# A change to a kernel

A Trainium2 kernel in Tile for eight cores. Each change is traced through the code before it is run; then its result is given, and at the end why.

## The inputs

From the reference program:

~~~python
D_MODEL = 2048
BATCH = 1
SEQ = 256
DEPTH = 2
N_A = DEPTH // 2
N_B = DEPTH - N_A
N_META = 16
CONV_WIDTH = 3
HEAD_DIM = 128
N_HEADS = D_MODEL // HEAD_DIM
D_FF = ((8 * D_MODEL // 3 + 255) // 256) * 256
BLOCK = 128
PAD = BLOCK - N_META
EPS = 1e-6
NEG = -1e30
kernel_name = "yoco_shortconv_forgetting_attn_meta"
_drawn_inputs = setup_float32
def setup_float32(seed: int = 0) -> dict:
    key = jax.random.key(0)
    ks = jax.random.split(key, 24)
    D, F, H, Dh = D_MODEL, D_FF, N_HEADS, HEAD_DIM
    nrm = lambda k, shape, s: jax.random.normal(k, shape, jnp.float32) * s
    gain = lambda k, shape: 1.0 + nrm(k, shape, 0.02)
    out_s = 0.5 / math.sqrt(DEPTH)
    return {
        "x": nrm(ks[0], (BATCH, SEQ, D), 1.0),
        "meta": nrm(ks[1], (N_META, D), 1.0),
        "a_norm": gain(ks[2], (N_A, D)),
        "a_w_in": nrm(ks[3], (N_A, D, 3 * D), D ** -0.5),
        "a_conv": nrm(ks[4], (N_A, CONV_WIDTH, D), CONV_WIDTH ** -0.5),
        "a_w_out": nrm(ks[5], (N_A, D, D), D ** -0.5 * out_s),
        "kv_norm": gain(ks[6], (D,)),
        "w_kv": nrm(ks[7], (D, 2 * H * Dh), D ** -0.5),
        "k_norm": gain(ks[8], (Dh,)),
        "w_f": nrm(ks[9], (D, H), D ** -0.5),
        "b_f": 3.0 + nrm(ks[10], (H,), 0.5),
        "b_norm": gain(ks[11], (N_B, D)),
        "b_w_q": nrm(ks[12], (N_B, D, H * Dh), D ** -0.5),
        "b_q_norm": gain(ks[13], (N_B, Dh)),
        "b_w_o": nrm(ks[14], (N_B, H * Dh, D), D ** -0.5 * out_s),
        "ffn_norm": gain(ks[15], (DEPTH, D)),
        "ffn_w_gu": nrm(ks[16], (DEPTH, D, 2 * F), D ** -0.5),
        "ffn_w_down": nrm(ks[17], (DEPTH, F, D), F ** -0.5 * out_s),
    }
def setup_float32(seed=0):
    import zlib
    import numpy as np
    out = dict(_drawn_inputs(seed))
    spreads = {}
    factors = {'a_norm': 4.59,
     'kv_norm': 47.873,
     'k_norm': 53.11,
     'w_f': 3.758,
     'b_norm': 59.705,
     'b_q_norm': 56.218,
     'ffn_norm': 26.143,
     'b_f': 28.552}
    for name, (base, spread) in spreads.items():
        noise = np.random.default_rng([zlib.crc32(name.encode()), seed]).standard_normal(out[name].shape)
        drawn = base * np.exp(spread * noise) if base else spread * noise
        out[name] = __import__('jax').numpy.asarray(drawn.astype(out[name].dtype))
    for name, factor in factors.items():
        out[name] = (out[name] * factor).astype(out[name].dtype)
    return out
def setup_inputs():
    return {k: jnp.asarray(v).astype(jnp.bfloat16) for k, v in setup_float32(0).items()}
~~~

## The kernel

This version passes the check below.

~~~python
import contextlib
import math
import concourse.bass as bass
from concourse import mybir
BF, F16, F32 = mybir.dt.bfloat16, mybir.dt.float16, mybir.dt.float32
ACT = mybir.ActivationFunctionType
ALU = mybir.AluOpType
AX = mybir.AxisListType
SYNC = mybir.DependencyInfo(mybir.DependencyClass.Sync, mybir.DependencyReason.DATA)
NOSYNC = mybir.DependencyInfo(mybir.DependencyClass.NoSync, mybir.DependencyReason.DATA)
ORDER = (3, 4, 0, 1, 2)
GROUPS = [list(range(8))]
MESH = ("core_a", "core_b", "hbm")
D, L, S, FF = 2048, 272, 256, 5632
FC = FF // 8
EPS = 1e-6
NEG = -1e30
HS = 8
GS = 5
AS = 6
RS2 = 4
def input_shard_spec():
    return {
        "a_conv": (None, None, MESH),
        "a_w_out": (None, None, MESH),
        "w_f": (None, MESH),
        "b_f": (MESH,),
        "b_w_q": (None, None, MESH),
        "b_w_o": (None, None, MESH),
        "ffn_norm": (None, MESH),
        "ffn_w_down": (None, None, MESH),
    }
def kernel(tc, ins, outs):
    nc = tc.nc
    out = outs[0]
    V, A, P, T, SP = nc.vector, nc.scalar, nc.gpsimd, nc.tensor, nc.sync
    with contextlib.ExitStack() as es:
        es.enter_context(tc.manual_schedule(engines={mybir.EngineType.PE, mybir.EngineType.SP, mybir.EngineType.DVE, mybir.EngineType.Activation}))
        const = es.enter_context(tc.sbuf_pool(name="const", bufs=1))
        wp = es.enter_context(tc.sbuf_pool(name="wp", bufs=1))
        agp = es.enter_context(tc.sbuf_pool(name="agp", bufs=1))
        res = es.enter_context(tc.sbuf_pool(name="res", bufs=1))
        tmp = es.enter_context(tc.sbuf_pool(name="tmp", bufs=2))
        ps = es.enter_context(tc.psum_pool(name="ps", bufs=1))
        def mm_ps(name):
            return ps.tile([128, 512], F32, name=name, tag="mm", bufs=6)
        def aux_ps(name, dt=F32, n=512):
            return ps.tile([128, n], dt, name=name, tag="aux", bufs=2)
        last_silu = []
        def lnexp_tables():
            i = A.preload_act_table_set("natural_log_exp_and_others")
            if last_silu:
                tc.add_manual_dep(i.ins, last_silu[-1].ins.name, NOSYNC, reason="table order")
            return i
        xt = [wp.tile([128, D], BF, name=f"xt{t}", tag=f"wd{t}") for t in range(2)]
        mt = wp.tile([16, D], BF, name="mt", tag="wd2")
        rows0 = const.tile([16, 128], BF, name="rows0")
        A.dma_start(out=rows0[:], in_=ins["a_norm"][0].rearrange("(k p) -> k p", p=128))
        A.dma_start(out=mt[:], in_=ins["meta"][:, :])
        tab = lnexp_tables()
        def load_x(q):
            for t in range(2):
                SP.dma_start(out=xt[t][:, 512 * q : 512 * q + 512], in_=ins["x"][0, 128 * t : 128 * t + 128, 512 * q : 512 * q + 512])
        load_x(0)
        pid = nc.sync.partition_id()
        load_x(1)
        issued, gate = [], []
        def hold(op):
            gate.append(op)
        def load(t, src, pieces=1):
            n = t.shape[1]
            for i in range(pieces):
                lo, hi = n * i // pieces, n * (i + 1) // pieces
                d = SP.dma_start(out=t[:, lo:hi], in_=src[:, lo:hi])
                if len(issued) >= 4:
                    tc.add_manual_dep(d.ins, issued[-4].ins.name, SYNC, reason="loads in flight")
                while gate:
                    tc.add_manual_dep(d.ins, gate.pop().ins.name, SYNC, reason="exchange first")
                issued.append(d)
        def w256(name):
            return wp.tile([128, 8, 256], BF, name=name, tag="w256", bufs=10)
        def load256(src, name, off=None, flat=False):
            v = src.rearrange("(a r p) c -> p a r c" if flat else "(r a p) c -> p a r c", r=8, a=2)
            r = []
            for a in range(2):
                t = w256(f"{name}{a}")
                load(t[:], v[:, a] if off is None else v[:, a, :, bass.ds(off, 256)], 2)
                r.append(t)
            return r
        COLS = ((384, 256), (0, 384))
        gus, downs = [{}, {}], [{}, {}]
        def load_gum(l):
            v = ins["ffn_w_gu"][l].rearrange("(r a p) c -> p a r c", r=8, a=2)
            for a in range(2):
                t = gus[l]["m", a] = wp.tile([128, 8, 128], BF, name=f"gum{l}{a}", tag=f"gum{a}")
                for x in range(2):
                    load(t[:, :, 64 * x : 64 * x + 64], v[:, a, :, bass.ds(pid * FC + (x * FF + 640), 64)])
        def load_gu(l, gi, a, parts=(0, 1)):
            v = ins["ffn_w_gu"][l].rearrange("(r a p) c -> p a r c", r=8, a=2)
            c0, cw = COLS[gi]
            if 0 in parts:
                gus[l][gi, a] = wp.tile([128, 8, 2, cw], BF, name=f"gu{l}{gi}{a}", tag=f"gu{gi}{a}")
            t = gus[l][gi, a]
            for x in parts:
                load(t[:, :, x, :], v[:, a, :, bass.ds(pid * FC + (x * FF + c0), cw)], 2 + gi)
        def load_downm(l):
            m = downs[l]["m"] = wp.tile([128, 4, 256], BF, name=f"wdm{l}", tag="wdm")
            vm = ins["ffn_w_down"][l].rearrange("(j b q) c -> b q j c", b=2, q=FC)
            for b in range(2):
                load(m[b * 64 : b * 64 + 64], vm[b, 640:704])
        def load_down(l, k):
            v = ins["ffn_w_down"][l].rearrange("(r q) c -> q r c", q=FC)
            t = downs[l][k] = wp.tile([128, 8, 256], BF, name=f"wd{l}{k}", tag=f"wd{k}")
            load(t[:], v[128 * ORDER[k] : 128 * ORDER[k] + 128], 2)
        wide = const.tile([128, 512], BF, name="wide")
        V.memset(wide[:], 1.0)
        def keep_warm(n):
            p = mm_ps("warm")
            for _ in range(n):
                T.matmul(p[:], wide[:, 0:128], wide[:], start=True, stop=True)
        keep_warm(7)
        idf = const.tile([128, 128], F32, name="idf")
        V.memset(idf[:], 1.0)
        P.affine_select(idf[:], idf[:], [[-1, 128]], ALU.is_equal, 0.0, base=0, channel_multiplier=1)
        idb = const.tile([128, 128], BF, name="idb")
        V.tensor_copy(idb[:], idf[:])
        ones = const.tile([128, 128], BF, name="ones")
        V.memset(ones[:], 1.0)
        ones32 = const.tile([128, 128], F32, name="ones32")
        V.memset(ones32[:], 1.0)
        zrow = const.tile([2, L], F32, name="zrow")
        P.memset(zrow[:], 0.0)
        def cvec(val, name):
            t = const.tile([128, 1], F32, name=name)
            V.memset(t[:], val)
            return t
        eps_c = cvec(EPS, "eps_c")
        rs2_c = cvec(RS2 * math.log(2.0), "rs2_c")
        hs_c = cvec(HS * math.log(2.0), "hs_c")
        hn_c = cvec(EPS * EPS * 4.0**-RS2, "hn_c")
        hn8 = const.tile([8, 128], BF, name="hn8")
        V.memset(hn8[:], 128.0 / D * 4.0**-RS2)
        qs_c = cvec(-0.5 * math.log(128.0), "qs_c")
        u_pad = [res.tile([128, 2 + L], F32, name=f"u{a}") for a in range(2)]
        for a in range(2):
            V.memset(u_pad[a][:, 0:2], 0.0)
        def ag_tile(name, n=L, dt=F16):
            return agp.tile([128, 8, n], dt, name=name, tag="ag", bufs=6)
        def stat_tiles(name, n):
            return (
                agp.tile([8, 2, n], BF, name=f"{name}_all", tag="st", bufs=2),
                agp.tile([1, 2, n], BF, name=f"{name}_row", tag="str", bufs=2),
            )
        def stat_row(sqs, row, n, warm):
            p = aux_ps("stat_ps")
            for a in range(2):
                if warm:
                    keep_warm(4)
                T.matmul(p[0:1, :n], ones[:, 0:1], sqs[a], start=a == 0, stop=a == 1)
            A.copy(row[:, 0, :], p[0:1, :n])
            V.tensor_sub(row[:, 1, :], p[0:1, :n], row[:, 0, :])
            if warm:
                keep_warm(3)
        def send(cc, k, dst, src):
            inc = cc.remote_dma_broadcast_einops(dst, src, remote_sem=cc.sems[k], repeat="R p f -> S p R f")
            cc.wait_inc(cc.sems[k], inc, acquire=[dst])
        def send_rows(cc, k, dst, src):
            inc = cc.remote_dma_broadcast_einops(dst, src, remote_sem=cc.sems[k], repeat="R p t f -> S (R p) t f")
            cc.wait_inc(cc.sems[k], inc, acquire=[dst])
        def rsqrt(dst, src, n, mean, bias=None, dep=None):
            t = tmp.tile([128, L], F32, name="lnt", tag="fc")
            i = A.activation(t[:, :n], src, ACT.Ln, bias=eps_c[:], scale=1.0 / mean)
            if dep is not None:
                tc.add_manual_dep(i.ins, dep.ins.name, NOSYNC, reason="table order")
            A.activation(dst, t[:, :n], ACT.Exp, bias=0.0 if bias is None else bias[:], scale=-0.5)
        def rs_tile(st, n, name, bias=None, dep=None):
            p = aux_ps("rs_ps")
            for t in range(2):
                T.matmul(p[:, :n], ones[0:8, :], st[:, t, :], start=t == 0, stop=t == 1)
            r = tmp.tile([128, L], F32, name=name, tag="rs")
            rsqrt(r[:, :n], p[:, :n], n, D, bias, dep)
            return r
        def half_mm(p, w, col, rhs, a, n, off=0, first=None, last=None):
            first = a == 0 if first is None else first
            last = a == 1 if last is None else last
            for r in range(8):
                T.matmul(p[:, :n], w[a][:, r, col : col + 128], rhs[a][:, r, off : off + n], start=first and r == 0, stop=last and r == 7)
        w_in = ins["a_w_in"][0]
        wc = [w256("wc0"), w256("wc1")]
        for q in range(4):
            v = w_in[512 * q : 512 * q + 512, bass.ds(pid * 256 + D, 256)].rearrange("(r p) c -> p r c", p=128)
            load(wc[q // 2][:, 4 * (q % 2) : 4 * (q % 2) + 4], v)
            if q == 0:
                load_x(2)
                load_x(3)
        rows = const.tile([44, 128], BF, name="rows")
        SP.dma_start(out=rows[0:6, :], in_=ins["a_conv"][0].rearrange("j (a p) -> (j a) p", p=128))
        SP.dma_start(out=rows[6:10, :], in_=ins["ffn_norm"].rearrange("l (a p) -> (l a) p", p=128))
        SP.dma_start(out=rows[10:26, :], in_=ins["kv_norm"].rearrange("(k p) -> k p", p=128))
        SP.dma_start(out=rows[26:42, :], in_=ins["b_norm"][0].rearrange("(k p) -> k p", p=128))
        SP.dma_start(out=rows[42:43, :], in_=ins["k_norm"][:].unsqueeze(0))
        SP.dma_start(out=rows[43:44, :], in_=ins["b_q_norm"][0].unsqueeze(0))
        wh = load256(w_in, "wh", pid * 256 + 2 * D, True)
        xs = const.tile([128, 2, 256], BF, name="xs")
        hs = const.tile([16, 256], BF, name="hs")
        SP.dma_start(out=xs[:], in_=ins["x"][0, :, bass.ds(pid * 256, 256)].rearrange("(t p) c -> p t c", p=128))
        SP.dma_start(out=hs[:], in_=ins["meta"][:, bass.ds(pid * 256, 256)])
        wb = load256(w_in, "wb", pid * 256, True)
        wo1 = load256(ins["a_w_out"][0], "wo1")
        load_gum(0)
        a_ps = aux_ps("a_ps", BF, 1024)
        T.transpose(a_ps[:, 0:16], rows0[:], idb[0:16, 0:16])
        an = const.tile([128, 16], F32, name="an")
        V.tensor_copy(an[:], a_ps[:, 0:16])
        xa = [ag_tile(f"xa{i}") for i in range(2)]
        pc = [mm_ps("pc0"), mm_ps("pc1")]
        ss = const.tile([128, 3, 2], F32, name="ss")
        junk = wp.tile([128, 2, 1024], BF, name="junk", tag="wd3")
        def in_mm(p, w, m, k):
            i, r = k // 8, k % 8
            T.matmul(p[:, :L], w[i][:, r, 128 * m : 128 * m + 128], xa[i][:, r, :], start=k == 0, stop=k == 15)
        m_ps = aux_ps("m_ps", BF, 1024)
        for k in range(16):
            T.transpose(m_ps[:, 16 * k : 16 * k + 16], mt[:, 128 * k : 128 * k + 128], idb[0:16, 0:16])
        for i in range(2):
            V.tensor_mul(
                xa[i][:, :, 0:16],
                m_ps[:, 128 * i : 128 * i + 128].rearrange("p (k t) -> p k t", t=16),
                an[:, 8 * i : 8 * i + 8].unsqueeze(2).to_broadcast([128, 8, 16]),
            )
        for r in range(10):
            if r < 8:
                xT = ps.tile([128, 2, 512], BF, name="xT", tag="mm", bufs=6)
                for a in range(2):
                    c = slice(128 * (2 * r + a), 128 * (2 * r + a) + 128)
                    for t in range(2):
                        T.transpose(xT[:, a, 128 * t : 128 * t + 128], xt[t][:, c], idb[:])
                k = 2 * r
                V.tensor_scalar_mul(xa[k // 8][:, k % 8, 16:], xT[:, 0, :S], an[:, k : k + 1])
                A.mul(xa[k // 8][:, k % 8 + 1, 16:], xT[:, 1, :S], an[:, k + 1 : k + 2])
                if r in (1, 5):
                    i = r // 4
                    A.activation(junk[0:16, 0], mt[:, 1024 * i : 1024 * i + 1024], ACT.Square, accum_out=ss[0:16, 2, i : i + 1])
                if r in (3, 6):
                    i = r // 4
                    c = slice(1024 * i, 1024 * i + 1024)
                    A.activation(junk[:, 0], xt[0][:, c], ACT.Square, accum_out=ss[:, 0, i : i + 1])
                    V.scalar_tensor_tensor(junk[:, 1], xt[1][:, c], 1.0, xt[1][:, c], ALU.mult, ALU.mult, accum_out=ss[:, 1, i : i + 1])
            if r >= 2:
                for k in (2 * r - 4, 2 * r - 3):
                    for m in range(2):
                        in_mm(pc[m], wc, m, k)
        ga = [ag_tile(f"ga{a}") for a in range(2)]
        hog = [None, None]
        with tc.collective(replica_groups=GROUPS, shared_outs=[ga[0][:], ga[1][:]], sems=2) as cc:
            ph = [mm_ps("ph0"), mm_ps("ph1")]
            for k in range(16):
                in_mm(ph[0], wh, 0, k)
            V.tensor_add(ss[:, 0:2, 0], ss[:, 0:2, 0], ss[:, 0:2, 1])
            V.tensor_add(ss[0:16, 2, 0:1], ss[0:16, 2, 0:1], ss[0:16, 2, 1:2])
            rs_ps = aux_ps("rs_ps")
            for t in range(2):
                d = tmp.tile([128, 128], F32, name="d", tag="fa")
                V.tensor_scalar_mul(d[:], idf[:], ss[:, t, 0:1])
                T.matmul(rs_ps[:, 16 + 128 * t : 144 + 128 * t], ones32[:], d[:], start=True, stop=True)
            d = tmp.tile([16, 16], F32, name="dm", tag="z0", bufs=1)
            V.tensor_scalar_mul(d[:], idf[0:16, 0:16], ss[0:16, 2, 0:1])
            T.matmul(rs_ps[:, 0:16], ones32[0:16, :], d[:], start=True, stop=True)
            lnt = tmp.tile([128, L], F32, name="lnt", tag="fc")
            A.activation(lnt[:], rs_ps[:, :L], ACT.Ln, bias=eps_c[:], scale=1.0 / D)
            rsq = tmp.tile([128, L], F32, name="rsq", tag="fb")
            A.activation(rsq[:], lnt[:], ACT.Exp, scale=-1.0)
            rs = tmp.tile([128, L], F32, name="rs0", tag="rs")
            A.activation(rs[:], lnt[:], ACT.Exp, scale=-0.5)
            vecs_ps = aux_ps("vecs_ps", BF, 1024)
            T.transpose(vecs_ps[:, 0:44], rows[:], idb[0:44, 0:44])
            vec = const.tile([128, 44], F32, name="vec")
            V.tensor_copy(vec[:], vecs_ps[:, 0:44])
            convw = const.tile([128, 6], F32, name="convw")
            V.tensor_scalar_mul(convw[:], vec[:, 0:6], 2.0**-GS)
            ffng = const.tile([128, 4], F32, name="ffng")
            V.tensor_scalar_mul(ffng[:], vec[:, 6:10], 2.0**-HS)
            ffns = const.tile([128, 4], F32, name="ffns")
            V.tensor_scalar_mul(ffns[:], vec[:, 6:10], 2.0 ** (GS - HS))
            for k in range(16):
                in_mm(ph[1], wh, 1, k)
            cvs = [tmp.tile([128, L], F32, name=f"cv{m}", tag="fc") for m in range(2)]
            crs = [tmp.tile([128, L], F32, name=f"c{m}", tag="fa") for m in range(2)]
            for m in range(2):
                V.tensor_mul(crs[m][:], pc[m][:, :L], rsq[:])
            for m in range(2):
                V.tensor_mul(u_pad[m][:, 2:], ph[m][:, :L], crs[m][:])
                A.mul(cvs[m][:], u_pad[m][:, 0:L], convw[:, m : m + 1])
            for j in (1, 2):
                for m in range(2):
                    V.scalar_tensor_tensor(
                        cvs[m][:], u_pad[m][:, j : j + L], convw[:, 2 * j + m : 2 * j + m + 1], cvs[m][:], ALU.mult, ALU.add
                    )
            for m in range(2):
                V.tensor_mul(cvs[m][:], cvs[m][:], rs[:, :L])
            for m in range(2):
                p = mm_ps("pb")
                for k in range(16):
                    in_mm(p, wb, m, k)
                g = tmp.tile([128, L], F16, name="g", tag="hg")
                g_op = V.tensor_mul(g[:], p[:, :L], cvs[m][:])
                send(cc, m, ga[m][:], g[:])
            idh = const.tile([128, 128], F16, name="idh")
            A.copy(idh[:], idf[:])
            tri = const.tile([128, 128], BF, name="tri")
            P.memset(tri[:], 0.0)
            P.affine_select(tri[:], tri[:], [[-1, 128]], ALU.is_ge, NEG, base=0, channel_multiplier=1)
            sel = const.tile([66, 2, 128], BF, name="sel")
            P.memset(sel[:], 0.0)
            for i in range(3):
                P.affine_select(sel[:], sel[:], [[-1, 2], [0, 128]], ALU.not_equal, -1.0, base=-32 * i, channel_multiplier=1)
            cum3 = const.tile([66, L], BF, name="cum3")
            P.memset(cum3[:], 0.0)
            h = res.tile([128, 2, L], F32, name="h")
            hT = ps.tile([128, 2, 512], BF, name="hT", tag="mm", bufs=6)
            for a in range(2):
                T.transpose(hT[:, a, 0:16], hs[:, 128 * a : 128 * a + 128], idb[0:16, 0:16])
                for t in range(2):
                    T.transpose(hT[:, a, 16 + 128 * t : 144 + 128 * t], xs[:, t, 128 * a : 128 * a + 128], idb[:])
                A.copy(h[:, a], hT[:, a, :L])
            for m in range(2):
                hog[m] = tmp.tile([128, L], F32, name="hog", tag="hog")
                V.tensor_scalar_mul(hog[m][:], h[:, m], ffng[:, m : m + 1])
            keep_warm(7)
        hold(g_op)
        load_gu(0, 0, 0)
        load_gu(0, 0, 1, (0,))
        def out_half(cc, a, p, n, off, scale, gscale, dst, wait=False):
            g = tmp.tile([128, L], F16, name="hg", tag="hg")
            op = V.scalar_tensor_tensor(g[:, :n], p[:, :n], gscale, hog[a][:, off:], ALU.mult, ALU.add)
            send(cc, a, dst[:], g[:, :n])
            if a == 1 and wait:
                hold(op)
            V.scalar_tensor_tensor(h[:, a, off:], p[:, :n], scale, h[:, a, off:], ALU.mult, ALU.add)
            sq = tmp.tile([128, L], BF, name="sq", tag="sq")
            A.activation(sq[:, :n], h[:, a, off:], ACT.Square)
            return sq[:, :n]
        def gu_lhs(gu, i, x, a, r):
            if i == 5:
                return gu["m", a][:, r, :]
            gi, c = (0, 128 * (i - 3)) if i >= 3 else (1, 128 * i)
            return gu[gi, a][:, r, x, c : c + 128]
        def gu_half(p, gu, i, x, src, a, n):
            for r in range(8):
                T.matmul(p[:, :n], gu_lhs(gu, i, x, a, r), src[a][:, r, :n], start=a == 0 and r == 0, stop=a == 1 and r == 7)
        def silu_gate(pg, rs, n, lo, hi):
            gp = tmp.tile([128, L], F32, name="gp", tag="fa")
            e = tmp.tile([128, L], F32, name="e", tag="fb")
            V.tensor_mul(gp[lo:hi, :n], pg[lo:hi, :n], rs[lo:hi, :n])
            last_silu.append(A.activation(e[lo:hi, :n], gp[lo:hi, :n], ACT.Silu))
            return e
        def ffn_first(gu, src, n):
            r = []
            for name, i, x in (("pm", 5, 0), ("pg", 3, 0), ("pu", 3, 1)):
                p = mm_ps(name)
                gu_half(p, gu, i, x, src, 0, n)
                r.append(p)
            return r
        def ffn_up(l, gu, src, n, st, begun, extra, dep):
            pm, pg, pu = begun
            gu_half(pm, gu, 5, 0, src, 1, n)
            rs = rs_tile(st, n, "rsf", hs_c, dep)
            mixed = agp.tile([128, 9, L], F16, name=f"mx{l}", tag="mx")
            acts = [agp.tile([128, 8, L], F16, name=f"act{l}{i}", tag=f"act{i}") for i in ORDER]
            dst = [mixed[0:64, 1:9, :n], mixed[64:128, 0:8, :n]] + [t[:, :, :n] for t in acts]
            with tc.collective(replica_groups=GROUPS, shared_outs=dst, sems=7) as cc:
                e = silu_gate(pm, rs, n, 0, 64)
                gs = tmp.tile([128, L], F32, name="gs", tag="fc")
                V.scalar_tensor_tensor(gs[64:128, :n], e[0:64, :n], 2.0**-AS, rs[0:64, :n], ALU.mult, ALU.mult)
                am = tmp.tile([128, L], F16, name="am", tag="am")
                V.tensor_mul(am[64:128, :n], pm[64:128, :n], gs[64:128, :n])
                for b in range(2):
                    send(cc, b, dst[b], am[64:128, :n])
                for k, i in enumerate(ORDER):
                    if k:
                        pg, pu = mm_ps("pg"), mm_ps("pu")
                        gu_half(pg, gu, i, 0, src, 0, n)
                    gu_half(pg, gu, i, 0, src, 1, n)
                    e = silu_gate(pg, rs, n, 0, 128)
                    V.scalar_tensor_tensor(e[:, :n], e[:, :n], 2.0**-AS, rs[:, :n], ALU.mult, ALU.mult)
                    if k:
                        gu_half(pu, gu, i, 1, src, 0, n)
                    gu_half(pu, gu, i, 1, src, 1, n)
                    at = tmp.tile([128, L], F16, name="at", tag="at")
                    V.tensor_mul(at[:, :n], pu[:, :n], e[:, :n])
                    send(cc, 2 + k, dst[2 + k], at[:, :n])
                    extra(k)
            return mixed, acts
        def fold(t, raw, a, col, eng):
            for k in range(8):
                g = vec[:, col + 2 * k + a : col + 2 * k + a + 1]
                if eng is A:
                    A.mul(t[:, k], raw[a][:, k], g)
                else:
                    eng.tensor_scalar_mul(t[:, k], raw[a][:, k], g)
        def folded(name):
            return [wp.tile([128, 8, 256], F16, name=f"{name}{a}", tag="w256", bufs=10) for a in range(2)]
        h1a = [ag_tile(f"h1a{a}") for a in range(2)]
        st1, row1 = stat_tiles("s1", L)
        with tc.collective(replica_groups=GROUPS, shared_outs=[h1a[0][:], h1a[1][:], st1[:]], sems=3) as cc:
            p = [mm_ps("po0"), mm_ps("po1")]
            for a in range(2):
                for m in range(2):
                    half_mm(p[m], wo1, 128 * m, ga, a, L)
            sqs = [out_half(cc, m, p[m], L, 0, 2.0**GS, ffns[:, m : m + 1], h1a[m], True) for m in range(2)]
            stat_row(sqs, row1, L, True)
            send_rows(cc, 2, st1[:], row1[:])
        load_gu(0, 0, 1, (1,))
        load_gu(0, 1, 0)
        load_gu(0, 1, 1)
        load_downm(0)
        for k in range(5):
            load_down(0, k)
        wk_raw = load256(ins["w_kv"], "wkr", pid * 256)
        wq_raw = load256(ins["b_w_q"][0], "wqr")
        wf_raw = const.tile([128, 16, 2], BF, name="wf_raw")
        A.dma_start(out=wf_raw[:], in_=ins["w_f"].rearrange("(k p) h -> p k h", p=128))
        bf2 = const.tile([2, 1], BF, name="bf2")
        A.dma_start(out=bf2[:], in_=ins["b_f"][:].unsqueeze(1))
        begun = ffn_first(gus[0], h1a, L)
        mixed, acts = ffn_up(0, gus[0], h1a, L, st1, begun, lambda k: None, tab)
        for m in range(2):
            hog[m] = tmp.tile([128, L], F32, name="hog", tag="hog")
            V.tensor_scalar_mul(hog[m][:], h[:, m], 2.0**-RS2)
        bff = const.tile([2, 1], F32, name="bff")
        V.tensor_copy(bff[:], bf2[:])
        wff = const.tile([128, 16, 2], F16, name="wff")
        for j in range(2):
            V.tensor_mul(wff[:, :, j], wf_raw[:, :, j], vec[:, 10:26])
        def gate_half(a):
            for r in range(8):
                T.matmul(pf[0:2, :L], wff[:, 2 * r + a, :], h2a[a][:, r, :], start=a == 0 and r == 0, stop=a == 1 and r == 7)
        h2a = [ag_tile(f"h2a{a}") for a in range(2)]
        st2, row2 = stat_tiles("s2", L)
        with tc.collective(replica_groups=GROUPS, shared_outs=[h2a[0][:], h2a[1][:], st2[:]], sems=3) as cc:
            tab = lnexp_tables()
            sqs = []
            for m in range(2):
                p = mm_ps("pd")
                for j in range(4):
                    T.matmul(p[:, :L], downs[0]["m"][:, j, 128 * m : 128 * m + 128], mixed[:, 2 * j + 1, :L], start=j == 0, stop=False)
                for k in range(5):
                    for r in range(8):
                        T.matmul(p[:, :L], downs[0][k][:, r, 128 * m : 128 * m + 128], acts[k][:, r, :L], start=False, stop=k == 4 and r == 7)
                sqs.append(out_half(cc, m, p, L, 0, 2.0**AS, 2.0 ** (AS - RS2), h2a[m]))
                if m == 0:
                    wk, wq = folded("wk"), folded("wq")
                    fold(wk[0], wk_raw, 0, 10, V)
                    fold(wk[1], wk_raw, 1, 10, V)
                    fold(wq[0], wq_raw, 0, 26, A)
            pf, pk0, pq0 = (mm_ps(n) for n in ("pf", "pk0", "pq0"))
            gate_half(0)
            stat_row(sqs, row2, L, False)
            send_rows(cc, 2, st2[:], row2[:])
            fold(wq[1], wq_raw, 1, 26, V)
            half_mm(pk0, wk, 0, h2a, 0, L)
            half_mm(pq0, wq, 0, h2a, 0, S, off=16)
        wv_raw = load256(ins["w_kv"], "wvr", pid * 256 + D)
        wv = folded("wv")
        for a in range(2):
            fold(wv[a], wv_raw, a, 10, V)
        load_gum(1)
        load_gu(1, 0, 0)
        load_gu(1, 0, 1)
        wo2 = load256(ins["b_w_o"][0], "wo2")
        load_gu(1, 1, 0)
        def head_sq(p, n):
            sq = tmp.tile([128, L], BF, name="sqh", tag="sqh")
            A.activation(sq[:, :n], p[:, :n], ACT.Square, scale=EPS**-0.5)
            return sq
        def head_norm(sq, n, off, bias):
            pn = aux_ps("pn")
            for t in range(2):
                T.matmul(pn[:, :n], hn8[:], st2[:, t, off:], start=t == 0, stop=False)
            T.matmul(pn[:, :n], ones[:], sq[:, :n], start=False, stop=True)
            t = tmp.tile([128, L], F32, name="lnt", tag="fc")
            A.activation(t[:, :n], pn[:, :n], ACT.Ln, bias=hn_c[:], scale=EPS / 128)
            r = tmp.tile([128, L], F32, name="rn", tag="fb")
            A.activation(r[:, :n], t[:, :n], ACT.Exp, bias=0.0 if bias is None else bias[:], scale=-0.5)
            return r
        def normed(p, r, n, gcol, name):
            t = res.tile([128, n], F16, name=name)
            V.scalar_tensor_tensor(t[:], p[:, :n], vec[:, gcol : gcol + 1], r[:, :n], ALU.mult, ALU.mult)
            return t
        def scores(j):
            r = []
            for b in range(2):
                n = 144 + 128 * b
                p = mm_ps("psc")
                T.matmul(p[:, :n], sel[:, j, :], cum3[:, :n], start=True, stop=False)
                T.matmul(p[:, n - 128 : n], idb[:], tri[:], start=False, stop=False)
                T.matmul(p[:, :n], qn[j][:, 128 * b : 128 * b + 128], kn[j][:, :n], start=False, stop=True)
                r.append(p)
            return r
        def exps(j, psc):
            r = []
            for b in range(2):
                n = 144 + 128 * b
                mx = tmp.tile([128, 1], F32, name="mxx", tag="mxx")
                V.reduce_max(mx[:], psc[b][:, :n], axis=AX.X, negate=True)
                t = res.tile([128, n], F16, name=f"pr{j}{b}")
                sm = tmp.tile([128, 1], F32, name="sm", tag="sm")
                A.activation(t[:], psc[b][:, :n], ACT.Exp, bias=mx[:], accum_out=sm[:])
                r.append((t, sm))
            return r
        def normalized(r):
            for t, sm in r:
                V.reciprocal(sm[:], sm[:])
                V.tensor_scalar_mul(t[:], t[:], sm[:])
        def p_transposed(j, r):
            pt = aux_ps("pt", F16, 1024)
            (p0, _), (p1, _) = r
            T.transpose(pt[:, 0:128], p0[:, 0:128], idh[:])
            T.transpose(pt[0:16, 384:512], p0[:, 128:144], idh[:])
            T.transpose(pt[:, 128:256], p1[:, 0:128], idh[:])
            T.transpose(pt[:, 256:384], p1[:, 128:256], idh[:])
            T.transpose(pt[0:16, 512:640], p1[:, 256:272], idh[:])
            t = res.tile([128, 640], F16, name=f"pT{j}")
            V.tensor_copy(t[:, 0:384], pt[:, 0:384])
            A.copy(t[0:16, 384:640], pt[0:16, 384:640])
            return t
        def v_scaled(pv):
            vT = tmp.tile([128, L], F16, name="vT", tag="vT")
            V.tensor_mul(vT[:], pv[:, :L], rs[:])
            return vT
        def v_tokens(vT):
            pvt = aux_ps("pvt", F16, 1024)
            for k in range(3):
                w = min(128, L - 128 * k)
                T.transpose(pvt[0:w, 128 * k : 128 * k + 128], vT[:, 128 * k : 128 * k + w], idh[:])
            vt = tmp.tile([128, 384], F16, name="vt", tag="vt")
            V.tensor_copy(vt[:, 0:256], pvt[:, 0:256])
            A.copy(vt[0:16, 256:384], pvt[0:16, 256:384])
            return vt
        def attend(cc, j, vt, pT):
            po = mm_ps("pot")
            T.matmul(po[:, :256], vt[:, 0:128], pT[:, 0:256], start=True, stop=False)
            T.matmul(po[:, 0:128], vt[0:16, 128:256], pT[0:16, 384:512], start=False, stop=False)
            T.matmul(po[:, 128:256], vt[:, 128:256], pT[:, 256:384], start=False, stop=False)
            T.matmul(po[:, 128:256], vt[0:16, 256:384], pT[0:16, 512:640], start=False, stop=True)
            o = tmp.tile([128, S], F16, name="o", tag="o")
            op = V.tensor_copy(o[:], po[:, :S])
            send(cc, j, oa[j][:], o[:])
            return op
        oa = [ag_tile(f"oa{j}", S) for j in range(2)]
        with tc.collective(replica_groups=GROUPS, shared_outs=[oa[0][:], oa[1][:]], sems=2) as cc:
            gate_half(1)
            half_mm(pk0, wk, 0, h2a, 1, L)
            half_mm(pq0, wq, 0, h2a, 1, S, off=16)
            k0 = head_sq(pk0, L)
            rs = rs_tile(st2, L, "rsa", rs2_c, tab)
            q0 = head_sq(pq0, S)
            kn, qn = [None, None], [None, None]
            pk1 = mm_ps("pk1")
            half_mm(pk1, wk, 128, h2a, 0, L)
            rk0 = head_norm(k0, L, 0, None)
            z = tmp.tile([2, L], F32, name="z", tag="z0", bufs=1)
            V.tensor_mul(z[:], pf[0:2, :L], rs[0:2, :])
            V.tensor_scalar_add(z[:], z[:], bff[:])
            fe = tmp.tile([2, L], F32, name="fe", tag="z1", bufs=1)
            A.activation(fe[:], z[:], ACT.Abs)
            A.activation(fe[:], fe[:], ACT.Exp, scale=-1.0)
            A.activation(fe[:], fe[:], ACT.Ln, bias=1.0)
            kn[0] = normed(pk0, rk0, L, 42, "kn0")
            V.scalar_tensor_tensor(z[:], z[:], 0.0, fe[:], ALU.min, ALU.subtract)
            cum = res.tile([2, L], F32, name="cum")
            V.tensor_tensor_scan(cum[:], z[:], zrow[:], 0.0, ALU.add, ALU.add)
            half_mm(pk1, wk, 128, h2a, 1, L)
            rq0 = head_norm(q0, S, 16, qs_c)
            k1 = head_sq(pk1, L)
            pq1 = mm_ps("pq1")
            half_mm(pq1, wq, 128, h2a, 0, S, off=16)
            half_mm(pq1, wq, 128, h2a, 1, S, off=16)
            A.copy(cum3[0:2], cum[:])
            qn[0] = normed(pq0, rq0, S, 43, "qn0")
            V.tensor_sub(fe[:], cum[:], cum3[0:2])
            mid = tmp.tile([2, L], BF, name="mid", tag="mid", bufs=1)
            V.tensor_copy(mid[:], fe[:])
            V.tensor_sub(cum3[64:66], fe[:], mid[:])
            V.tensor_copy(cum3[32:34], mid[:])
            q1 = head_sq(pq1, S)
            rk1 = head_norm(k1, L, 0, None)
            kn[1] = normed(pk1, rk1, L, 42, "kn1")
            pv0 = mm_ps("pv0")
            half_mm(pv0, wv, 0, h2a, 0, L)
            psc0 = scores(0)
            r0 = exps(0, psc0)
            rq1 = head_norm(q1, S, 16, qs_c)
            half_mm(pv0, wv, 0, h2a, 1, L)
            normalized(r0)
            qn[1] = normed(pq1, rq1, S, 43, "qn1")
            vT0 = v_scaled(pv0)
            pv1 = mm_ps("pv1")
            half_mm(pv1, wv, 128, h2a, 0, L)
            psc1 = scores(1)
            pT0 = p_transposed(0, r0)
            r1 = exps(1, psc1)
            half_mm(pv1, wv, 128, h2a, 1, L)
            vt0 = v_tokens(vT0)
            keep_warm(2)
            vT1 = v_scaled(pv1)
            normalized(r1)
            vt1 = v_tokens(vT1)
            keep_warm(1)
            attend(cc, 0, vt0, pT0)
            keep_warm(1)
            pT1 = p_transposed(1, r1)
            keep_warm(2)
            hold(attend(cc, 1, vt1, pT1))
            keep_warm(5)
            load_gu(1, 1, 1)
            for m in range(2):
                hog[m] = tmp.tile([128, L], F32, name="hog", tag="hog")
                V.tensor_scalar_mul(hog[m][:], h[:, m], ffng[:, 2 + m : 3 + m])
        h3a = [ag_tile(f"h3a{a}", S) for a in range(2)]
        st3, row3 = stat_tiles("s3", S)
        with tc.collective(replica_groups=GROUPS, shared_outs=[h3a[0][:], h3a[1][:], st3[:]], sems=3) as cc:
            p = [mm_ps("pr0"), mm_ps("pr1")]
            for a in range(2):
                for m in range(2):
                    half_mm(p[m], wo2, 128 * m, oa, a, S)
                if a == 0:
                    keep_warm(5)
            sqs = [out_half(cc, m, p[m], S, 16, 1.0, ffng[:, 2 + m : 3 + m], h3a[m], True) for m in range(2)]
            stat_row(sqs, row3, S, True)
            send_rows(cc, 2, st3[:], row3[:])
        load_downm(1)
        for k in range(5):
            load_down(1, k)
        h3t = res.tile([128, 2, 256], F32, name="h3t")
        def extra1(k):
            if k == 1:
                for t in range(2):
                    pt = aux_ps("pht")
                    for a in range(2):
                        T.transpose(pt[:, 128 * a : 128 * a + 128], h[:, a, 16 + 128 * t : 144 + 128 * t], idf[:])
                    V.tensor_copy(h3t[:, t], pt[:, :256])
        begun = ffn_first(gus[1], h3a, S)
        mixed, acts = ffn_up(1, gus[1], h3a, S, st3, begun, extra1, None)
        pieces = ((0, 0, 256), (1, 0, 128), (1, 128, 128))
        ot = [ag_tile(f"ot{i}", w, BF) for i, (_, _, w) in enumerate(pieces)]
        with tc.collective(replica_groups=GROUPS, shared_outs=[o[:] for o in ot], sems=3) as cc:
            for i, (t, c, w) in enumerate(pieces):
                p = mm_ps("pe")
                q = slice(128 * t, 128 * t + 128)
                for j in range(4):
                    T.matmul(p[:, :w], mixed[:, 2 * j + 1, q], downs[1]["m"][:, j, c : c + w], start=j == 0, stop=False)
                for k in range(5):
                    for r in range(8):
                        T.matmul(p[:, :w], acts[k][:, r, q], downs[1][k][:, r, c : c + w], start=False, stop=k == 4 and r == 7)
                y = tmp.tile([128, 256], BF, name="y", tag="y")
                V.scalar_tensor_tensor(y[:, :w], p[:, :w], 2.0**AS, h3t[:, t, c : c + w], ALU.mult, ALU.add)
                send(cc, i, ot[i][:], y[:, :w])
                dst = out[0, 128 * t : 128 * t + 128, :].rearrange("p (r c) -> p r c", r=8)
                SP.dma_start(out=dst[:, :, c : c + w], in_=ot[i][:])
~~~

## The check

Each version is built for the chip and then run in the instruction-level simulator with its race detector on. The run must end, and the outputs must be finite and agree with the reference within bounds. A version can fail by a data race, a semaphore race, a deadlock, NaN or inf, wrong values, a read of memory that it has not written, or a refusal by the build. The simulator fills memory that was never written with NaN and refuses most reads of bytes that still belong to an earlier tile. Tile gives a tile its slot at its first write; tiles of one tag take their slots in the order in which the code first writes them, while other ready work may be reordered; a deadlock over slots is found when the kernel is built.

## Change 1, to the kernel above

~~~diff
--- before.py
+++ after.py
@@ -151,16 +151,12 @@
                 agp.tile([8, 2, n], BF, name=f"{name}_all", tag="st", bufs=2),
                 agp.tile([1, 2, n], BF, name=f"{name}_row", tag="str", bufs=2),
             )
-        def stat_row(sqs, row, n, warm):
+        def stat_row(sqs, row, n):
             p = aux_ps("stat_ps")
             for a in range(2):
-                if warm:
-                    keep_warm(4)
-                T.matmul(p[0:1, :n], ones[:, 0:1], sqs[a], start=a == 0, stop=a == 1)
+                T.matmul(p[0:1, :n], ones[:, 0:1], sqs[a][:, :n], start=a == 0, stop=a == 1)
             A.copy(row[:, 0, :], p[0:1, :n])
             V.tensor_sub(row[:, 1, :], p[0:1, :n], row[:, 0, :])
-            if warm:
-                keep_warm(3)
         def send(cc, k, dst, src):
             inc = cc.remote_dma_broadcast_einops(dst, src, remote_sem=cc.sems[k], repeat="R p f -> S p R f")
             cc.wait_inc(cc.sems[k], inc, acquire=[dst])
@@ -180,11 +176,11 @@
             r = tmp.tile([128, L], F32, name=name, tag="rs")
             rsqrt(r[:, :n], p[:, :n], n, D, bias, dep)
             return r
-        def half_mm(p, w, col, rhs, a, n, off=0, first=None, last=None):
-            first = a == 0 if first is None else first
-            last = a == 1 if last is None else last
+        def halves(n):
+            return ((0, n // 2), (n // 2, n))
+        def half_mm(p, w, col, rhs, a, n, off=0):
             for r in range(8):
-                T.matmul(p[:, :n], w[a][:, r, col : col + 128], rhs[a][:, r, off : off + n], start=first and r == 0, stop=last and r == 7)
+                T.matmul(p[:, :n], w[a][:, r, col : col + 128], rhs[a][:, r, off : off + n], start=a == 0 and r == 0, stop=a == 1 and r == 7)
         w_in = ins["a_w_in"][0]
         wc = [w256("wc0"), w256("wc1")]
         for q in range(4):
@@ -216,9 +212,9 @@
         pc = [mm_ps("pc0"), mm_ps("pc1")]
         ss = const.tile([128, 3, 2], F32, name="ss")
         junk = wp.tile([128, 2, 1024], BF, name="junk", tag="wd3")
-        def in_mm(p, w, m, k):
+        def in_mm(p, w, m, k, lo=0, hi=L):
             i, r = k // 8, k % 8
-            T.matmul(p[:, :L], w[i][:, r, 128 * m : 128 * m + 128], xa[i][:, r, :], start=k == 0, stop=k == 15)
+            T.matmul(p[:, : hi - lo], w[i][:, r, 128 * m : 128 * m + 128], xa[i][:, r, lo:hi], start=k == 0, stop=k == 15)
         m_ps = aux_ps("m_ps", BF, 1024)
         for k in range(16):
             T.transpose(m_ps[:, 16 * k : 16 * k + 16], mt[:, 128 * k : 128 * k + 128], idb[0:16, 0:16])
@@ -252,7 +248,7 @@
                         in_mm(pc[m], wc, m, k)
         ga = [ag_tile(f"ga{a}") for a in range(2)]
         hog = [None, None]
-        with tc.collective(replica_groups=GROUPS, shared_outs=[ga[0][:], ga[1][:]], sems=2) as cc:
+        with tc.collective(replica_groups=GROUPS, shared_outs=[ga[0][:], ga[1][:]], sems=4) as cc:
             ph = [mm_ps("ph0"), mm_ps("ph1")]
             for k in range(16):
                 in_mm(ph[0], wh, 0, k)
@@ -298,13 +294,14 @@
                     )
             for m in range(2):
                 V.tensor_mul(cvs[m][:], cvs[m][:], rs[:, :L])
-            for m in range(2):
-                p = mm_ps("pb")
-                for k in range(16):
-                    in_mm(p, wb, m, k)
-                g = tmp.tile([128, L], F16, name="g", tag="hg")
-                g_op = V.tensor_mul(g[:], p[:, :L], cvs[m][:])
-                send(cc, m, ga[m][:], g[:])
+            gt = [tmp.tile([128, L], F16, name="g", tag="hg") for _ in range(2)]
+            for t, (lo, hi) in enumerate(halves(L)):
+                for m in range(2):
+                    p = mm_ps("pb")
+                    for k in range(16):
+                        in_mm(p, wb, m, k, lo, hi)
+                    g_op = V.tensor_mul(gt[m][:, lo:hi], p[:, : hi - lo], cvs[m][:, lo:hi])
+                    send(cc, 2 * t + m, ga[m][:, :, lo:hi], gt[m][:, lo:hi])
             idh = const.tile([128, 128], F16, name="idh")
             A.copy(idh[:], idf[:])
             tri = const.tile([128, 128], BF, name="tri")
@@ -326,44 +323,43 @@
             for m in range(2):
                 hog[m] = tmp.tile([128, L], F32, name="hog", tag="hog")
                 V.tensor_scalar_mul(hog[m][:], h[:, m], ffng[:, m : m + 1])
-            keep_warm(7)
         hold(g_op)
         load_gu(0, 0, 0)
         load_gu(0, 0, 1, (0,))
-        def out_half(cc, a, p, n, off, scale, gscale, dst, wait=False):
-            g = tmp.tile([128, L], F16, name="hg", tag="hg")
-            op = V.scalar_tensor_tensor(g[:, :n], p[:, :n], gscale, hog[a][:, off:], ALU.mult, ALU.add)
-            send(cc, a, dst[:], g[:, :n])
-            if a == 1 and wait:
-                hold(op)
-            V.scalar_tensor_tensor(h[:, a, off:], p[:, :n], scale, h[:, a, off:], ALU.mult, ALU.add)
-            sq = tmp.tile([128, L], BF, name="sq", tag="sq")
-            A.activation(sq[:, :n], h[:, a, off:], ACT.Square)
-            return sq[:, :n]
+        def residual_add(cc, k, a, p, lo, hi, off, scale, gscale, dst, g, sq):
+            op = V.scalar_tensor_tensor(g[:, lo:hi], p[:, : hi - lo], gscale, hog[a][:, off + lo : off + hi], ALU.mult, ALU.add)
+            send(cc, k, dst[:, :, lo:hi], g[:, lo:hi])
+            hv = h[:, a, off + lo : off + hi]
+            V.scalar_tensor_tensor(hv, p[:, : hi - lo], scale, hv, ALU.mult, ALU.add)
+            A.activation(sq[:, lo:hi], hv, ACT.Square)
+            return op
+        def out_tiles():
+            g = [tmp.tile([128, L], F16, name="hg", tag="hg") for _ in range(2)]
+            return g, [tmp.tile([128, L], BF, name="sq", tag="sq") for _ in range(2)]
         def gu_lhs(gu, i, x, a, r):
             if i == 5:
                 return gu["m", a][:, r, :]
             gi, c = (0, 128 * (i - 3)) if i >= 3 else (1, 128 * i)
             return gu[gi, a][:, r, x, c : c + 128]
-        def gu_half(p, gu, i, x, src, a, n):
+        def gu_half(p, gu, i, x, src, a, lo, hi):
             for r in range(8):
-                T.matmul(p[:, :n], gu_lhs(gu, i, x, a, r), src[a][:, r, :n], start=a == 0 and r == 0, stop=a == 1 and r == 7)
+                T.matmul(p[:, lo:hi], gu_lhs(gu, i, x, a, r), src[a][:, r, lo:hi], start=a == 0 and r == 0, stop=a == 1 and r == 7)
         def silu_gate(pg, rs, n, lo, hi):
             gp = tmp.tile([128, L], F32, name="gp", tag="fa")
             e = tmp.tile([128, L], F32, name="e", tag="fb")
             V.tensor_mul(gp[lo:hi, :n], pg[lo:hi, :n], rs[lo:hi, :n])
             last_silu.append(A.activation(e[lo:hi, :n], gp[lo:hi, :n], ACT.Silu))
             return e
-        def ffn_first(gu, src, n):
-            r = []
-            for name, i, x in (("pm", 5, 0), ("pg", 3, 0), ("pu", 3, 1)):
-                p = mm_ps(name)
-                gu_half(p, gu, i, x, src, 0, n)
-                r.append(p)
-            return r
+        def ffn_first(gu, src, n, between):
+            r = [(mm_ps(name), i, x) for name, i, x in (("pm", 5, 0), ("pg", 3, 0), ("pu", 3, 1))]
+            for lo, hi in halves(n):
+                for a in range(2):
+                    for p, i, x in r:
+                        gu_half(p, gu, i, x, src, a, lo, hi)
+                    between()
+            return [p for p, _, _ in r]
         def ffn_up(l, gu, src, n, st, begun, extra, dep):
             pm, pg, pu = begun
-            gu_half(pm, gu, 5, 0, src, 1, n)
             rs = rs_tile(st, n, "rsf", hs_c, dep)
             mixed = agp.tile([128, 9, L], F16, name=f"mx{l}", tag="mx")
             acts = [agp.tile([128, 8, L], F16, name=f"act{l}{i}", tag=f"act{i}") for i in ORDER]
@@ -379,13 +375,13 @@
                 for k, i in enumerate(ORDER):
                     if k:
                         pg, pu = mm_ps("pg"), mm_ps("pu")
-                        gu_half(pg, gu, i, 0, src, 0, n)
-                    gu_half(pg, gu, i, 0, src, 1, n)
+                        for a in range(2):
+                            gu_half(pg, gu, i, 0, src, a, 0, n)
                     e = silu_gate(pg, rs, n, 0, 128)
                     V.scalar_tensor_tensor(e[:, :n], e[:, :n], 2.0**-AS, rs[:, :n], ALU.mult, ALU.mult)
                     if k:
-                        gu_half(pu, gu, i, 1, src, 0, n)
-                    gu_half(pu, gu, i, 1, src, 1, n)
+                        for a in range(2):
+                            gu_half(pu, gu, i, 1, src, a, 0, n)
                     at = tmp.tile([128, L], F16, name="at", tag="at")
                     V.tensor_mul(at[:, :n], pu[:, :n], e[:, :n])
                     send(cc, 2 + k, dst[2 + k], at[:, :n])
@@ -402,14 +398,23 @@
             return [wp.tile([128, 8, 256], F16, name=f"{name}{a}", tag="w256", bufs=10) for a in range(2)]
         h1a = [ag_tile(f"h1a{a}") for a in range(2)]
         st1, row1 = stat_tiles("s1", L)
-        with tc.collective(replica_groups=GROUPS, shared_outs=[h1a[0][:], h1a[1][:], st1[:]], sems=3) as cc:
-            p = [mm_ps("po0"), mm_ps("po1")]
-            for a in range(2):
+        with tc.collective(replica_groups=GROUPS, shared_outs=[h1a[0][:], h1a[1][:], st1[:]], sems=5) as cc:
+            g, sqs = out_tiles()
+            for t, (lo, hi) in enumerate(halves(L)):
+                p = [mm_ps("po0"), mm_ps("po1")]
+                for a in range(2):
+                    for m in range(2):
+                        half_mm(p[m], wo1, 128 * m, ga, a, hi - lo, lo)
                 for m in range(2):
-                    half_mm(p[m], wo1, 128 * m, ga, a, L)
-            sqs = [out_half(cc, m, p[m], L, 0, 2.0**GS, ffns[:, m : m + 1], h1a[m], True) for m in range(2)]
-            stat_row(sqs, row1, L, True)
-            send_rows(cc, 2, st1[:], row1[:])
+                    op = residual_add(cc, 2 * t + m, m, p[m], lo, hi, 0, 2.0**GS, ffns[:, m : m + 1], h1a[m], g[m], sqs[m])
+            hold(op)
+            calls = []
+            def after_first():
+                if not calls:
+                    stat_row(sqs, row1, L)
+                    send_rows(cc, 4, st1[:], row1[:])
+                calls.append(1)
+            begun = ffn_first(gus[0], h1a, L, after_first)
         load_gu(0, 0, 1, (1,))
         load_gu(0, 1, 0)
         load_gu(0, 1, 1)
@@ -422,7 +427,6 @@
         A.dma_start(out=wf_raw[:], in_=ins["w_f"].rearrange("(k p) h -> p k h", p=128))
         bf2 = const.tile([2, 1], BF, name="bf2")
         A.dma_start(out=bf2[:], in_=ins["b_f"][:].unsqueeze(1))
-        begun = ffn_first(gus[0], h1a, L)
         mixed, acts = ffn_up(0, gus[0], h1a, L, st1, begun, lambda k: None, tab)
         for m in range(2):
             hog[m] = tmp.tile([128, L], F32, name="hog", tag="hog")
@@ -439,7 +443,7 @@
         st2, row2 = stat_tiles("s2", L)
         with tc.collective(replica_groups=GROUPS, shared_outs=[h2a[0][:], h2a[1][:], st2[:]], sems=3) as cc:
             tab = lnexp_tables()
-            sqs = []
+            g, sqs = out_tiles()
             for m in range(2):
                 p = mm_ps("pd")
                 for j in range(4):
@@ -447,7 +451,7 @@
                 for k in range(5):
                     for r in range(8):
                         T.matmul(p[:, :L], downs[0][k][:, r, 128 * m : 128 * m + 128], acts[k][:, r, :L], start=False, stop=k == 4 and r == 7)
-                sqs.append(out_half(cc, m, p, L, 0, 2.0**AS, 2.0 ** (AS - RS2), h2a[m]))
+                residual_add(cc, m, m, p, 0, L, 0, 2.0**AS, 2.0 ** (AS - RS2), h2a[m], g[m], sqs[m])
                 if m == 0:
                     wk, wq = folded("wk"), folded("wq")
                     fold(wk[0], wk_raw, 0, 10, V)
@@ -455,7 +459,7 @@
                     fold(wq[0], wq_raw, 0, 26, A)
             pf, pk0, pq0 = (mm_ps(n) for n in ("pf", "pk0", "pq0"))
             gate_half(0)
-            stat_row(sqs, row2, L, False)
+            stat_row(sqs, row2, L)
             send_rows(cc, 2, st2[:], row2[:])
             fold(wq[1], wq_raw, 1, 26, V)
             half_mm(pk0, wk, 0, h2a, 0, L)
@@ -619,16 +623,26 @@
                 V.tensor_scalar_mul(hog[m][:], h[:, m], ffng[:, 2 + m : 3 + m])
         h3a = [ag_tile(f"h3a{a}", S) for a in range(2)]
         st3, row3 = stat_tiles("s3", S)
-        with tc.collective(replica_groups=GROUPS, shared_outs=[h3a[0][:], h3a[1][:], st3[:]], sems=3) as cc:
-            p = [mm_ps("pr0"), mm_ps("pr1")]
-            for a in range(2):
+        with tc.collective(replica_groups=GROUPS, shared_outs=[h3a[0][:], h3a[1][:], st3[:]], sems=5) as cc:
+            g, sqs = out_tiles()
+            p = [[mm_ps(f"pr{t}{m}") for m in range(2)] for t in range(2)]
+            for t, (lo, hi) in enumerate(halves(S)):
                 for m in range(2):
-                    half_mm(p[m], wo2, 128 * m, oa, a, S)
-                if a == 0:
-                    keep_warm(5)
-            sqs = [out_half(cc, m, p[m], S, 16, 1.0, ffng[:, 2 + m : 3 + m], h3a[m], True) for m in range(2)]
-            stat_row(sqs, row3, S, True)
-            send_rows(cc, 2, st3[:], row3[:])
+                    half_mm(p[t][m], wo2, 128 * m, oa, 0, hi - lo, lo)
+            keep_warm(5)
+            for t, (lo, hi) in enumerate(halves(S)):
+                for m in range(2):
+                    half_mm(p[t][m], wo2, 128 * m, oa, 1, hi - lo, lo)
+                    op = residual_add(cc, 2 * t + m, m, p[t][m], lo, hi, 16, 1.0, ffng[:, 2 + m : 3 + m], h3a[m], g[m], sqs[m])
+            hold(op)
+            keep_warm(2)
+            calls = []
+            def after_first():
+                if not calls:
+                    stat_row(sqs, row3, S)
+                    send_rows(cc, 4, st3[:], row3[:])
+                calls.append(1)
+            begun = ffn_first(gus[1], h3a, S, after_first)
         load_downm(1)
         for k in range(5):
             load_down(1, k)
@@ -640,7 +654,6 @@
                     for a in range(2):
                         T.transpose(pt[:, 128 * a : 128 * a + 128], h[:, a, 16 + 128 * t : 144 + 128 * t], idf[:])
                     V.tensor_copy(h3t[:, t], pt[:, :256])
-        begun = ffn_first(gus[1], h3a, S)
         mixed, acts = ffn_up(1, gus[1], h3a, S, st3, begun, extra1, None)
         pieces = ((0, 0, 256), (1, 0, 128), (1, 128, 128))
         ot = [ag_tile(f"ot{i}", w, BF) for i, (_, _, w) in enumerate(pieces)]
~~~

### Trace

1. Hunks, in diff order.
   - `stat_row` loses its `warm` argument and its `keep_warm` calls; it slices `sqs[a][:, :n]`.
   - `halves(n)` is added; `half_mm` loses `first` and `last`.
   - `in_mm` takes `lo, hi` and writes `p[:, : hi - lo]`.
   - The `ga` collective goes from 2 to 4 semaphores, with two tiles `gt` (tag "hg") and four "pb" tiles (tag "mm").
   - The closing `keep_warm(7)` there goes.
   - `out_half` becomes `residual_add` plus `out_tiles` (tags "hg" and "sq").
   - `gu_half` takes `lo, hi`; `ffn_first` now runs both `a` and both halves, with a callback; `ffn_up` loses its `a = 1` passes for pm and the first pg/pu.
   - The h1a collective has 5 semaphores and now holds `ffn_first(gus[0], ...)`; the old call after the weight loads is removed.
   - The h2a collective uses `residual_add`.
   - The h3a collective has 5 semaphores, four "pr" tiles, and now holds `ffn_first(gus[1], ...)`; the old call is removed.

2. `halves(272)` gives (0,136) and (136,272); `halves(256)` gives (0,128) and (128,256). In the ga block, trip t=0, m=0 writes pb[:, :136] from 16 matmuls, start at k=0 and stop at k=15. The multiply fills gt[0][:, 0:136] and send 0 goes to ga[0][:, :, 0:136]. The last trip, t=1, m=1, uses semaphore 3 and columns 136 to 272. The indices `2*t+m` are 0, 1, 2, 3 for 4 semaphores, each used once, so no wait can be met by another send's increment.

3. Shapes: the destination slice is [128, 8, 136] and the source is [128, 136], which matches "R p f -> S p R f" with eight ranks. Both halves of ga are written before the h1a matmuls read `rhs[a][:, r, off : off + n]` with off = lo and n = 136, the exact columns of one send.

4. Do two accumulation groups share a bank in `ffn_first`? `gu_half(p, gu, i, x, src, a, lo, hi)` writes p[:, lo:hi], and the second half's `start` falls in the bank that holds the first half. The Trainium skill's PSUM page states that a `first_mm` matmul clears the written bits of the whole 2 KiB bank but not the data. The loop order is half, then a, then p. For pm the first half gets a=0 (8 matmuls) and a=1 (8 matmuls, stop at r=7) before the second half's start. No later matmul touches columns 0 to 136, so the cleared bits there change nothing. TensorE matmuls complete in program order by that page. The doubt closes on `for a in range(2):` standing inside `for lo, hi in halves(n):`.

5. Is the h1a read inside its own collective legal? The final block of the unchanged text reads `ot[i][:]` inside its own collective after `send`, and `send` issues `cc.wait_inc(..., acquire=[dst])` on the same slice that is later read. The h1a sends use 0 to 3 and the statistics send uses 4, for 5 semaphores.

6. `after_first` runs on the first `between()` call, after half 0 and a=0. By then both t trips of `residual_add` have been traced, so sqs[0] and sqs[1] are written over 0:136 and 136:272. `stat_row` reads [:, :272]. The row is full when sent.

7. Moving `ffn_first` changes what precedes it. In layer 0 it reads `gus[0]["m", a]` and `gus[0][0, a]` through `gu_lhs`. The writers before the new position are `load_gum(0)`, which loads both a and both x; `load_gu(0, 0, 0)`, with default parts (0, 1); and `load_gu(0, 0, 1, (0,))`, which creates the [128, 8, 2, 256] tile for a=1 and loads only x=0.

8. The x=1 half of that tile is written by `load_gu(0, 0, 1, (1,))`. That line is unchanged and stands after the h1a `with` block. Before the change, `begun = ffn_first(gus[0], h1a, L)` came after it, and even so did only a=0. The new call is inside the block, hence before it.

9. Does the new call need x=1 of a=1? The list in `ffn_first` has ("pu", 3, 1), so i=3, x=1. `gu_lhs` takes gi=0, c=0 and returns `gu[gi, a][:, r, x, c : c + 128]`. Trip one, half 0, a=0: gu[0,0][:, r, 1, 0:128], loaded. Next, half 0, a=1: pm reads gum1, loaded; pg reads gu[0,1][:, r, 0, 0:128], loaded; pu reads gu[0,1][:, r, 1, 0:128] for r = 0 to 7, for which no write has been issued. Half 1, a=1 repeats the same read.

10. Could dependency tracking put the later load first? The dependency between the two is taken from traced order: the matmul comes first as a reader and the DMA later as a writer, so the edge found is write-after-read, which holds the DMA back until the matmuls are done. The PE and SP queues are also in the manual schedule. The tag "gu01" is new for this tile, so no earlier tile's weights stand there; those 8 × 256 elements per partition are unwritten when read.

11. Remaining places. Layer 1's `load_gum(1)`, `load_gu(1, 0, 0)` and `load_gu(1, 0, 1)` all precede the h3a block, with both parts, so the same move there is sound.

12. Slots of tag "mm" in the h3a block: pr00, pr01, pr10, pr11, warm, warm make 6, then pm takes a slot that an earlier tile frees. In the h1a block: four po tiles, pm and pg make 6; pu takes a slot that earlier readers free. "hg" and "sq" have two slots and two live tiles each.

13. Does `hold(op)` close a cycle? The gated load is `load_gu(0, 0, 1, (1,))`, waiting on the last DVE `op` and on the pu matmuls; neither waits on that load, which is exactly the trouble of step 10. No hang follows.

14. Weighing: semaphores, PSUM groups and slots close. The certain fault, on every schedule, is that pu's a=1 matmuls in layer 0 read gu[0,1][:, :, 1, 0:128] before any DMA writes it. The forecast is a read of never-written memory, with NaN as its consequence if it were let through.

Verdict before the run: it reads memory that it has not written, or goes out of bounds (chance of passing: 3 in 100).

### Result

The version read memory that it had not written, or went out of bounds.

~~~text
concourse.bass_interp.WorkerFailure: Worker process crashed during simulation: 1 (exit code 1), 2 (exit code 1), 3 (exit code 1), 4 (exit code 1), 5 (exit code 1), 6 (exit code 1), 7 (exit code 1), 8 (exit code 1)
Worker 1 raised RuntimeError: Attempt to read data for sbuf tensor gu001_536 (id: 68) accessed memory that's uninitialized
(The other workers' errors are in this exception's `raised`, and on stderr.)
~~~

## Trying a fix

Steps 8 and 9 found it: the message's tensor gu001 is `f"gu{l}{gi}{a}"` with l=0, gi=0, a=1. Its x=1 part must be loaded above the `ffn_first(gus[0], ...)` call that reads it. Step 11 clears layer 1, so one load with default parts suffices.

~~~diff
--- before.py
+++ after.py
@@ -326,5 +326,5 @@
         hold(g_op)
         load_gu(0, 0, 0)
-        load_gu(0, 0, 1, (0,))
+        load_gu(0, 0, 1)
         def residual_add(cc, k, a, p, lo, hi, off, scale, gscale, dst, g, sq):
             op = V.scalar_tensor_tensor(g[:, lo:hi], p[:, : hi - lo], gscale, hog[a][:, off + lo : off + hi], ALU.mult, ALU.add)
@@ -416,5 +416,4 @@
                 calls.append(1)
             begun = ffn_first(gus[0], h1a, L, after_first)
-        load_gu(0, 0, 1, (1,))
         load_gu(0, 1, 0)
         load_gu(0, 1, 1)
~~~

Both parts of gu[0, 1] now precede `ffn_first(gus[0], ...)` in the traced order, so the pu matmuls wait for their weights. The tag "gu01" gains no tile and no space. `hold(op)` falls on the first piece of `load_gu(0, 1, 0)`, which closes no cycle. What remains is a fault the crash hid: a race on the half-width sends, or one in the h3a block, which this run may not have reached. Chance of passing: 86 in 100.

The patched version passed the check.

The run confirms the cause and the forecast; the patched version was not run on a chip. The patch cures the fault and keeps the change's structure. It gives up the hold on the x=1 load, which `hold(op)` kept behind the first multiply-add of the h1a block's last `residual_add` call. `load_gu(0, 0, 1, (1,))` placed between `hold(op)` and `begun = ffn_first(gus[0], h1a, L, after_first)` would keep that hold.

## Why change 1 failed

By the code and the runs, Tile makes a read wait for a writer that stands earlier in the code, and a later load of the same bytes becomes a write that waits for the read. In the passing kernel the x=1 load stood above `begun`, and the a=1 operands were read only in `ffn_up`, later still.

A chip would be harmed too: the matmul would multiply whatever those SBUF bytes held, giving wrong layer-0 sums (not run).

The trace in hindsight. The forecast before the first run was right, and by the real cause. Steps 8 and 9 decided it, and the printed tensor name confirms exactly that tile. A recount of the 136-column halves, the semaphore indices 0 to 3 plus 4, the six "mm" slots and the 8 × 256 unwritten elements per partition agrees with the code. Step 10's order, reader before writer, fits the message.

The patched version keeps the new collectives, halves and PSUM groups and passes, so the conclusions of steps 2 to 6, 11 and 12 hold in the simulator. Step 13 is not tested by that run as it stands: the pu matmuls now wait on the x=1 load instead of the load on them, and `hold(op)` gates `load_gu(0, 1, 0)`. None of this settles anything about the chip.

To carry over. When a matmul call is moved earlier or starts to cover more operand halves, list each weight slice it reads and find the load of that very slice above it in the code, including loads split by a `parts` argument.
